# A change to a kernel

A Trainium2 kernel in raw Bass. Each change is traced through the code before it is run; then its result is given, and at the end why.

## The inputs

From the reference program:

~~~python
D_MODEL = 2048
BATCH = 1
SEQ = 256
DEPTH = 2
N_A_LAYERS = DEPTH // 2
N_B_LAYERS = DEPTH - N_A_LAYERS
MLA_HEADS = 16
Q_LORA = 512
KV_LORA = 512
QK_NOPE = 128
QK_ROPE = 64
QK_HEAD = QK_NOPE + QK_ROPE
V_HEAD = 128
MLA_WIDTH = MLA_HEADS * V_HEAD
A_IN_COLS = Q_LORA + KV_LORA + QK_ROPE + MLA_WIDTH
ROPE_THETA = 10000.0
Q_BLOCK = 128
DIL_GROUPS = ((128, 1), (512, 4), (2048, 16))
N_GROUPS = 3
DIL_HEADS = 16
DIL_HEAD_DIM = 128
DIL_WIDTH = DIL_HEADS * DIL_HEAD_DIM
B_Q_COLS = N_GROUPS * DIL_WIDTH
B_IN_COLS = B_Q_COLS + DIL_WIDTH
KV_SHARED_COLS = 2 * N_GROUPS * DIL_WIDTH
LOOKBACK = 128
BAND_BLK = 128
ALIBI_MAX = 8.0
EPS = 1e-6
NEG_INF = -1e30
kernel_name = "yoco_mla_dilated_alibi_hybrid"
_drawn_inputs = setup_inputs
def setup_inputs(seed: int = 0) -> dict:
    key = jax.random.key(seed)
    ks = jax.random.split(key, 20)
    f32 = jnp.float32
    def w(k, shape, fan_in):
        return jax.random.normal(k, shape, f32) * (fan_in ** -0.5)
    def gain(k, shape):
        return 1.0 + 0.02 * jax.random.normal(k, shape, f32)
    nA, nB = N_A_LAYERS, N_B_LAYERS
    return {
        "x": jax.random.normal(ks[0], (BATCH, SEQ, D_MODEL), f32),
        "a_ln": gain(ks[1], (nA, D_MODEL)),
        "a_w_in": w(ks[2], (nA, D_MODEL, A_IN_COLS), D_MODEL),
        "a_ln_q": gain(ks[3], (nA, Q_LORA)),
        "a_w_q_up": w(ks[4], (nA, Q_LORA, MLA_HEADS * QK_HEAD), Q_LORA),
        "a_ln_kv": gain(ks[5], (nA, KV_LORA)),
        "a_w_kv_up": w(ks[6], (nA, KV_LORA, MLA_HEADS * (QK_NOPE + V_HEAD)), KV_LORA),
        "a_q_norm": gain(ks[7], (nA, QK_HEAD)),
        "a_k_norm": gain(ks[8], (nA, QK_HEAD)),
        "a_w_o": w(ks[9], (nA, MLA_WIDTH, D_MODEL), MLA_WIDTH),
        "kv_ln": gain(ks[10], (D_MODEL,)),
        "kv_w": w(ks[11], (D_MODEL, KV_SHARED_COLS), D_MODEL),
        "kv_k_norm": gain(ks[12], (N_GROUPS, DIL_HEAD_DIM)),
        "b_ln": gain(ks[13], (nB, D_MODEL)),
        "b_w_in": w(ks[14], (nB, D_MODEL, B_IN_COLS), D_MODEL),
        "b_q_norm": gain(ks[15], (nB, N_GROUPS, DIL_HEAD_DIM)),
        "b_w_o": w(ks[16], (nB, DIL_WIDTH, D_MODEL), DIL_WIDTH),
    }
def setup_inputs(seed=0):
    import zlib
    import numpy as np
    out = dict(_drawn_inputs(seed))
    spreads = {}
    factors = {'a_ln': 8.0,
     'a_ln_q': 8.0,
     'a_ln_kv': 8.0,
     'a_q_norm': 8.0,
     'a_k_norm': 8.0,
     'kv_ln': 8.0,
     'kv_k_norm': 8.0,
     'b_ln': 8.0,
     'b_q_norm': 8.0}
    for name, (base, spread) in spreads.items():
        noise = np.random.default_rng([zlib.crc32(name.encode()), seed]).standard_normal(out[name].shape)
        drawn = base * np.exp(spread * noise) if base else spread * noise
        out[name] = __import__('jax').numpy.asarray(drawn.astype(out[name].dtype))
    for name, factor in factors.items():
        out[name] = (out[name] * factor).astype(out[name].dtype)
    return out
~~~

## The kernel

This version passes the check below. Parts that the changes do not touch are left out, as marked.

~~~python
from contextlib import ExitStack
import numpy as np
import concourse.bass as bass
from concourse import mybir
F32 = mybir.dt.float32
F32R = mybir.dt.float32r
ALU = mybir.AluOpType
ACT = mybir.ActivationFunctionType
AX_X = mybir.AxisListType.X
P = 128
HP = P // 2
SEQ = 256
D = 2048
KC = D // P
TILES = SEQ // P
HEADS = 16
PAIRS = HEADS // 2
LORA = 512
LC = LORA // P
ROPE = 64
# ... lines 21 to 27 left out
STEP = 2 * 512
SET_UPS = 2 + 2
MLA_STEPS = 8
Q_STEP = 2 * 384
# ... lines 32 to 39 stand in the diff
B_QUARTERS = B_STEPS // 2
MLA_FILL_0 = 3
OUT_A_FILL_0 = MLA_FILL_0 + 3 * PAIRS
B_FILL_0 = OUT_A_FILL_0 + 4
# ... lines 44 to 47 left out
Q01, K01, K2V0, V12, Q2GATE = range(5)
B_CHAINS = [(Q01, 3, 4), (K01, 7, 4), (K2V0, 11, 2), (Q2GATE, 19, 2)]
MLA_CHAIN_0 = 2
B_CHAIN_0 = MLA_CHAIN_0 + 2 * PAIRS
# ... lines 52 to 54 left out
UNITS = 4
# ... lines 56 to 63 left out
def mla_units(i, s, later):
    return [(i - back, back % 2, stage, s + 8 * (back - 1) - 3 - stage)
            for back in (2, 1) if back <= later
            for stage in (3, 2, 1, 0) if 0 <= s + 8 * (back - 1) - 3 - stage < UNITS]
def b_round(i, k):
# ... lines 69 to 74 stand in the diff
GAIN_COLS = {}
_at = 0
for _n, _w in (("a_ln", KC), ("kv_ln", KC), ("b_ln", KC), ("ln_q", LC), ("ln_kv", LC), ("q_nope", 1), ("k_nope", 1),
# ... lines 78 to 87 left out
    _at += _w
N_MLA_CONSTS = CONST_COLS["sin"][1]
# ... lines 90 to 96 stand in the diff
            return ctx.enter_context(nc.sbuf_tensor(name, shape, dt))
        def sem(name):
            return ctx.enter_context(nc.semaphore(name))
# ... lines 100 to 104 left out
        xa = split_pair("xa", [P, KC, SEQ])
# ... lines 106 to 111 left out
        k_per = sb("k_per", [P, TILES, ROPE])
        pe_sq = sb("pe_sq", [P, TILES, ROPE])
        pe_ss = sb("pe_ss", [P, TILES])
# ... lines 115 to 117 left out
        gate = sb("gate", [P, 2, TILES, 2 * P])
# ... lines 119 to 135 left out
        r_half = sb("r_half", [P, TILES])
# ... lines 137 to 140 left out
        acc = ctx.enter_context(nc.psum_tensor("acc", [P, 2, TILES, 512], F32))
        score = ctx.enter_context(nc.psum_tensor("score", [P, 512], F32))
# ... lines 143 to 160 left out
        k_pe = cst("k_pe").rearrange("p (t d) -> p t d", t=TILES)
# ... lines 162 to 200 left out
        slot_used = sem("slot_used")
# ... lines 202 to 217 left out
        rows_ready = sem("rows_ready")
        turn_full = sem("turn_full")
        turn_read = sem("turn_read")
        rot_step = sem("rot_step")
        pe_T_ready = sem("pe_T_ready")
        pe_turned = sem("pe_turned")
        pe_ready = sem("pe_ready")
        pe_sums = sem("pe_sums")
        pe_rotated = sem("pe_rotated")
        pe_squares = sem("pe_squares")
        v_act = sem("v_act")
        v_dve = sem("v_dve")
        tables = sem("tables")
        gate_tanh = sem("gate_tanh")
        gate_step = sem("gate_step")
        gate_done = sem("gate_done")
# ... lines 234 to 253 left out
        def _(sp):
            def load_x(m):
                sp.dma_start(x_two(m), xT[:, 2 * m:2 * m + 2]).then_inc(x_loaded[m], 16)
            def load(n, static_n, src, width):
                s = static_n % RING
                if static_n >= RING:
                    sp.wait_ge(lo_ready, step_count(n, static_n) - (RING - 1))
                sp.dma_start(raw[:, s, 0:width], src).then_inc(raw_full[s], 16)
            load_x(0)
            sp.dma_start(gain[:], gains).then_inc(gains_loaded, 16)
            load_x(1)
            for n in range(1, 2 * 8):
# ... lines 266 to 268 left out
                if n == 7:
                    sp.dma_start(ident[:], identity).then_inc(loaded, 16)
                    sp.dma_start(phase[:, 0:N_MLA_CONSTS], consts).then_inc(loaded, 16)
# ... lines 272 to 287 stand in the diff
            with sp.Fori(0, PAIRS) as i:
                for s in range(B_STEPS):
                    load((i, B_STEPS), B_0 + s, w_b[i, s], STEP)
# ... lines 291 to 293 left out
            for j in range(OUT_FILLS):
                for t, signal in enumerate((h_half, h_ready)):
                    sp.wait_ge(signal, OUT_FILLS + j + 1)
                    sp.dma_start(out_tok[:, t, 512 * j:512 * j + 512], h[:, t, 512 * j:512 * j + 512]).then_inc(stored, 16)
            sp.wait_ge(stored, 32 * OUT_FILLS)
        @block.gpsimd
        def _(pool):
# ... lines 301 to 340 left out
        def _(act):
            def highs(n, static_n, width=STEP, count=2):
                for k in range(count):
                    m = n + k if isinstance(n, int) else n
                    sn = static_n + k
                    s = sn % RING
                    if sn >= RING:
                        act.wait_ge(slot_used, step_count(m, sn) - (RING - 1))
                    if isinstance(m, int):
                        act.wait_ge(raw_full[s], 16 * (m // RING + 1))
                    else:
                        act.wait_ge(raw_full[s], m[0] * (16 * m[1] // RING) + 16 * (sn // RING + 1))
                    nc.scalar.activation(w[0][:, s, 0:width], raw[:, s, 0:width], ACT.Copy).then_inc(hi_ready, 1)
# ... lines 354 to 357 left out
            def stream_squares(j):
                act.wait_ge(h_ready, j + 1)
                for t in range(TILES):
                    last = nc.scalar.activation(rows[:, j % 2, t], h[:, t, 512 * j:512 * j + 512], ACT.Square,
                                                accum_out=h_ss[:, t, j:j + 1])
                last.then_inc(x_squares, 1)
            def stream_highs(dst, ln, m):
                act.wait_ge(h_turned, m + 1)
                for c in range(2):
                    last = nc.scalar.activation(dst[0][:, 2 * m + c], h_turned_to(m)[:, c], ACT.Copy,
                                                scale=gn(ln)[:, 2 * m + c:2 * m + c + 1])
# ... lines 369 to 372 left out
            def chain_squares(c, buf, steps, pair, width):
                act.wait_ge(slot_used, steps)
                nc.scalar.activation(rows[:, buf, :, 0:width], acc[:, pair, :, 0:width], ACT.Square)\
                    .then_inc(squares, 1)
# ... lines 377 to 383 left out
            def latent_highs(c, k):
                ln = gn("ln_kv" if c == 0 else "ln_q")
                act.wait_ge(turn_full, 2 * c + k + 1)
                for m in range(2):
                    last = nc.scalar.activation(lat[0][:, c, 2 * k + m], latent_bank(c, k)[:, m * SEQ:(m + 1) * SEQ],
                                                ACT.Copy, scale=ln[:, 2 * k + m:2 * k + m + 1])
                last.then_inc(lat_hi, 1)
# ... lines 391 to 402 left out
            act.dma_start(raw[:, 0, 0:STEP // 2], w_in[0, :, 0:STEP // 2]).then_inc(first_full, 16)
            act.dma_start(raw[:, 0, STEP // 2:STEP], w_in[0, :, STEP // 2:STEP]).then_inc(raw_full[0], 16)
# ... lines 405 to 410 left out
            nc.scalar.activation(half[:], half[:], ACT.Copy).then_inc(tables_loaded, 1)
            act.wait_ge(gains_loaded, 16)
            act.wait_ge(x_loaded[0], 16)
            nc.scalar.activation(xa[0][:, 0], x_chunk(0), ACT.Copy, scale=gn("a_ln")[:, 0:1]).then_inc(first_x_hi, 1)
            act.wait_ge(first_full, 16)
            nc.scalar.activation(w[0][:, 0, 0:STEP // 2], raw[:, 0, 0:STEP // 2], ACT.Copy).then_inc(first_hi, 1)
            nc.scalar.activation(xa[0][:, 1], x_chunk(1), ACT.Copy, scale=gn("a_ln")[:, 1:2]).then_inc(x_split, 1)
            act.wait_ge(raw_full[0], 16)
            nc.scalar.activation(w[0][:, 0, STEP // 2:STEP], raw[:, 0, STEP // 2:STEP], ACT.Copy).then_inc(hi_ready, 1)
            act.wait_ge(x_loaded[1], 16)
            nc.scalar.activation(xa[0][:, 2], x_chunk(2), ACT.Copy, scale=gn("a_ln")[:, 2:3]).then_inc(first_x_hi, 1)
            act.wait_ge(raw_full[1], 16)
            nc.scalar.activation(w[0][:, 1, 0:STEP // 2], raw[:, 1, 0:STEP // 2], ACT.Copy).then_inc(first_hi, 1)
            nc.scalar.activation(xa[0][:, 3], x_chunk(3), ACT.Copy, scale=gn("a_ln")[:, 3:4]).then_inc(x_split, 1)
            nc.scalar.activation(w[0][:, 1, STEP // 2:STEP], raw[:, 1, STEP // 2:STEP], ACT.Copy).then_inc(hi_ready, 1)
# ... lines 426 to 432 stand in the diff
                    token_squares(n - 7)
                if n == 11:
                    chain_squares(0, 0, 8, 0, LORA)
                if n == 12:
                    half_r(0)
                if n in (13, 14):
                    latent_highs(0, n - 13)
                if n == 15:
                    chain_squares(1, 1, 16, 1, LORA)
# ... lines 442 to 467 stand in the diff
            def mla_keys_turned(par, rnd):
                base = par * 768
# ... lines 470 to 481 left out
            def mla_attend(i, s, later):
                for pair, _, stage, u in mla_units(i, s, later):
                    if stage == 3:
                        unit_store(pair * UNITS + u, pair, u)
                    if stage == 1:
# ... lines 487 to 516 stand in the diff
                if k in H_SQUARES_AT:
                    stream_squares(H_SQUARES_AT.index(k))
# ... lines 519 to 524 left out
            def b_attend(i, s):
                if s == 1:
                    turned(b_round(i, 0), qT[:, 1024:1536], 512, q_gain[:, 2:3])
                for stage, u in b_units(s):
                    U = (i - 1) * UNITS + (B_UNIT_0 + u)
                    if stage == 3:
                        band_store((i - 1) * UNITS + u, i - 1, u)
                    if stage == 1:
                        if u:
                            act.wait_ge(out_made, (i - 1) * UNITS + u)
# ... lines 535 to 585 left out
            def turned_swapped(rnd, g):
                act.wait_ge(turn_full, rnd + 1)
                dst, src = (x.rearrange("p (a h k) -> p a h k", h=2, k=HP) for x in (kT[:, g * 512:(g + 1) * 512], turn[:]))
                for half in range(2):
                    last = nc.scalar.activation(dst[:, :, 1 - half], src[:, :, half], ACT.Copy,
                                                scale=gn("k_group")[:, g:g + 1])
# ... lines 592 to 609 left out
        def _(dve):
            def lows(n, static_n, width=STEP):
                s = static_n % RING
                dve.wait_ge(hi_ready, step_count(n, static_n) + 1)
                nc.vector.tensor_tensor(w[1][:, s, 0:width], raw[:, s, 0:width], w[0][:, s, 0:width].bitcast(F32),
                                        ALU.subtract).then_inc(lo_ready, 1)
# ... lines 616 to 624 left out
            def latent_lows(c, k):
                ln = gn("ln_kv" if c == 0 else "ln_q")
                dve.wait_ge(lat_hi, 2 * c + k + 1)
                for m in range(2):
                    last = nc.vector.scalar_tensor_tensor(
                        out=lat[1][:, c, 2 * k + m], in0=latent_bank(c, k)[:, m * SEQ:(m + 1) * SEQ],
                        scalar=ln[:, 2 * k + m:2 * k + m + 1], in1=lat[0][:, c, 2 * k + m].bitcast(F32),
                        op0=ALU.mult, op1=ALU.subtract)
                last.then_inc(turn_read, 1)
# ... lines 634 to 682 left out
            def band_mask(U, B, u, bias, iteration):
# ... lines 684 to 687 left out
                for rows_at, first in ((slice(0, HP), P), (slice(HP, P), 0)):
                    last = nc.vector.tensor_tensor_reduce(
                        out=prob[rows_at, u % 2, 0:BAND], in0=score[rows_at, first:first + BAND], in1=bias[rows_at],
                        scale=1.0, scalar=-3e38, op0=ALU.add, op1=ALU.max, accum_out=top[rows_at, u:u + 1])
# ... lines 692 to 695 left out
            def band_gate(U, u, g, gates_so_far):
                if u == 0:
                    dve.wait_ge(gate_done, gates_so_far)
                dve.wait_ge(den_ready, U + 1)
                nc.vector.tensor_scalar(og[:, u % 2], g, den_inv[:, u:u + 1], None, ALU.mult).then_inc(og_ready, 1)
# ... lines 701 to 711 left out
            def unit_out(U, u, g, gates_so_far):
                if u == 0:
                    dve.wait_ge(gate_done, gates_so_far)
                dve.wait_ge(den_ready, U + 1)
                if u >= 2:
                    dve.wait_ge(og_turned, U - 1)
                dve.wait_ge(pv_ready, U + 1)
                nc.vector.scalar_tensor_tensor(out=og[:, u % 2], in0=pv, scalar=den_inv[:, u:u + 1], in1=g,
                                               op0=ALU.mult, op1=ALU.mult).then_inc(og_ready, 1)
            def gates(k, dst, pair, col=0):
                dve.wait_ge(gate_tanh, k + 1)
                nc.vector.scalar_tensor_tensor(out=dst, in0=dst, scalar=1.0, in1=acc[:, pair, :, col:col + 256],
                                               op0=ALU.add, op1=ALU.mult).then_inc(gate_step, 1)
                dve.wait_ge(gate_step, k + 1)
                for t in range(TILES):
                    last = nc.vector.tensor_scalar(dst[:, t], dst[:, t], r_half[:, t:t + 1], None, ALU.mult)
                last.then_inc(gate_done, 1)
# ... lines 729 to 760 left out
            for m2, name in enumerate(("q_rope", "k_rope")):
# ... lines 762 to 767 left out
                last.then_inc(tables, 1)
            def rotate(which, src, dst, units, step):
                def table(m):
                    return ropes[:, which, m].rearrange("p (t u d) -> p t u d", t=TILES, u=1).broadcast_to([P, TILES, units, HALF])
                lo, hi = src[:, :, :, 0:HALF], src[:, :, :, HALF:ROPE]
                a, b = rot_a[:, :, 0:units], rot_b[:, :, 0:units]
                nc.vector.tensor_tensor(a[:, :, :, 0:HALF], lo, table(0), ALU.mult)
                nc.vector.tensor_tensor(b[:, :, :, 0:HALF], hi, table(3), ALU.mult)
                nc.vector.tensor_tensor(a[:, :, :, HALF:ROPE], hi, table(2), ALU.mult)
                nc.vector.tensor_tensor(b[:, :, :, HALF:ROPE], lo, table(1), ALU.mult).then_inc(rot_step, 1)
                dve.wait_ge(rot_step, step + 1)
                nc.vector.tensor_tensor(dst[:, :, :, 0:HALF], a[:, :, :, 0:HALF], b[:, :, :, 0:HALF], ALU.subtract)
                return nc.vector.tensor_tensor(dst[:, :, :, HALF:ROPE], a[:, :, :, HALF:ROPE], b[:, :, :, HALF:ROPE],
                                               ALU.add)
            def latent_rows(c):
# ... lines 783 to 789 stand in the diff
                if n == 12:
                    latent_rows(0)
                if n in (13, 14):
                    latent_lows(0, n - 13)
                if n == 15:
# ... lines 795 to 809 stand in the diff
                nc.vector.tensor_reduce(ss[:, 0, 0:4].rearrange("p (t u) -> p t u", t=TILES),
                                        rows[:, MLA_CHAIN_0 % 2, :, 0:256].rearrange("p t (u d) -> p t u d", u=2),
                                        AX_X, ALU.add).then_inc(sums, 1)
                dve.wait_ge(sums, c + 1)
                nc.vector.tensor_tensor(ss[:, 1, 0:4].rearrange("p (t u) -> p t u", t=TILES),
                                        ss[:, 0, 0:4].rearrange("p (t u) -> p t u", t=TILES),
                                        pe_ss[:].rearrange("p (t u) -> p t u", u=1).broadcast_to([P, TILES, 2]),
                                        ALU.add).then_inc(pe_sums, 1)
# ... lines 818 to 820 left out
            def mla_query_sums(i):
                c, buf = i * 2 + (MLA_CHAIN_0 + 1), (MLA_CHAIN_0 + 1) % 2
                dve.wait_ge(squares, c + 1)
                nc.vector.tensor_reduce(ss[:, 0, 0:4].rearrange("p (t u) -> p t u", t=TILES),
                                        rows[:, buf, :, 0:2 * QK].rearrange("p t (u d) -> p t u d", u=2),
                                        AX_X, ALU.add).then_inc(sums, 1)
                dve.wait_ge(sums, c + 1)
# ... lines 828 to 834 stand in the diff
                                        k_per[:].rearrange("p t (u d) -> p t u d", u=1)
# ... lines 836 to 842 stand in the diff
                dve.wait_ge(rot_step, i * 2 + 2)
                rope = rows[:, buf, :, 0:2 * QK].rearrange("p t (u d) -> p t u d", u=2)[:, :, :, P:QK]
                rotate(0, rope, rows[:, buf, :, 2 * QK:2 * QK + P].rearrange("p t (u d) -> p t u d", u=2), 2, i * 2 + 2)\
                    .then_inc(rows_ready, 1)
# ... lines 847 to 887 stand in the diff
                for t in range(TILES):
                    if h_0 and j == OUT_FILLS - 1 and not t:
                        dve.wait_ge(first_tile, 1)
                    else:
                        dve.wait_ge(slot_used, step_0 + OUT_FILL_END[j] + 1)
                    at = h[:, t, 512 * j:512 * j + 512]
# ... lines 894 to 900 stand in the diff
                    mla_query_rotate(PAIRS - 1)
                if k in OUT_FILL_END:
# ... lines 903 to 906 left out
                lows(OUT_A_0 + 4 + k, OUT_A_0 + 4 + k)
            def b_gates(i, s):
                for stage, u in b_units(s):
# ... lines 910 to 916 stand in the diff
                for stage, u in b_units(s):
                    U = (i - 1) * UNITS + (B_UNIT_0 + u)
# ... lines 919 to 922 left out
                    if stage == 0:
                        band_mask(U, (i - 1) * UNITS + u, u, alibi[:, u // 2, u % 2], i - 1)
            def b_rows(i, par, k):
                f, _, units = B_CHAINS[k]
# ... lines 927 to 933 stand in the diff
                for s in range(B_QUARTERS):
                    if attend:
# ... lines 936 to 949 left out
                    if s == 15:
                        dve.wait_ge(slot_used, i * B_STEPS + (B_0 + 32))
                        pair = (B_FILL_0 + par + V12) % 2
                        for dst, src, cols in band_values(pair, 1):
# ... lines 954 to 960 stand in the diff
            with dve.Fori(0, (PAIRS - 2) // 2) as t:
                b_pair(t * 2 + 2, 0, True)
# ... lines 963 to 973 left out
        def _(pe):
            def use_step(n, static_n):
                pe.wait_ge(lo_ready, step_count(n, static_n) + 1)
# ... lines 977 to 981 left out
            def project(n, static_n, count, pair, x, chunk_0, chunks, width, start, stop):
                for m in range(count):
                    slot = use_step(n + m if isinstance(n, int) else n, static_n + m)
                    for k in range(chunks):
                        first, final = m == 0 and k == 0, m == count - 1 and k == chunks - 1
                        for t in range(TILES):
                            last = three(acc[:, pair, t, 0:width],
                                         lambda a: x[a][:, chunk_0 + m * chunks + k, t * P:(t + 1) * P],
                                         lambda b: w[b][:, slot, k * width:(k + 1) * width],
                                         start and first, stop and final)
                    last.then_inc(slot_used, 1)
# ... lines 993 to 1038 left out
            for n in range(2):
# ... lines 1040 to 1054 left out
                last.then_inc(slot_used, 1)
# ... lines 1056 to 1065 left out
            slot = use_step(n, n)
            pe.wait_ge(rows_ready, 1)
            for c in range(KC):
# ... lines 1069 to 1074 stand in the diff
            for t in range(TILES):
# ... lines 1076 to 1081 stand in the diff
                for h in range(2):
                    for t in range(TILES):
                        nc.tensor.transpose(turn[:, h * SEQ + t * P:h * SEQ + (t + 1) * P],
# ... lines 1085 to 1089 left out
            def mla_score(U, par, u):
# ... lines 1091 to 1095 left out
                at = h * SEQ + t * P
# ... lines 1097 to 1104 left out
            def mla_attend(i, par, s, later):
                for pair, back, stage, u in mla_units(i, s, later):
                    rnd = mla_prob_round(i if back else i - 1, u)
                    U = pair * UNITS + u
                    if stage == 3:
                        unit_turn_out(U, u)
                    if stage == 2:
                        unit_pv(U, u, rnd, mla_values((par + back) % 2, u))
                    if stage == 1:
                        unit_turn(U, u, rnd, mla_keys_of(u))
                    if stage == 0:
                        if u == 0:
                            pe.wait_ge(turn_read, mla_round(i, 1))
# ... lines 1118 to 1144 stand in the diff
                    if s == 3:
                        mla_turn(i * 2 + MLA_CHAIN_0, MLA_CHAIN_0 % 2, mla_round(i, 1) if later else 4, og_bank, P, 2 * P)
# ... lines 1147 to 1155 stand in the diff
                    if q == 0:
                        if j >= 2:
# ... lines 1158 to 1169 left out
                        if final and (k, t) == (1, 0):
                            last.then_inc(first_tile, 1)
                    last.then_inc(slot_used, 1)
                    attend(at)
# ... lines 1174 to 1183 stand in the diff
                if u:
                    pe.wait_ge(mask_done, U)
# ... lines 1186 to 1210 left out
            def b_turn(i, k, rnd, blocks):
                pe.wait_ge(rows_ready, i * 4 + (B_CHAIN_0 + k + 1))
                buf = (B_CHAIN_0 + k) % 2
                turn_rows(rnd, [(rows[:, buf, t, (blocks + h) * P:(blocks + h + 1) * P], h * SEQ + t * P)
                                for h in range(2) for t in range(TILES)])
            def b_attend(i, s):
                if s == 1:
                    b_turn(i - 1, 3, b_round(i, 0), 0)
                for stage, u in b_units(s):
                    U = (i - 1) * UNITS + (B_UNIT_0 + u)
# ... lines 1221 to 1228 left out
            def accumulator_read(i, f, later_pair):
                rows = i * 4 + B_CHAIN_0
                if f == Q01 and later_pair:
                    pe.wait_ge(v_act, i * 2 + PAIRS)
# ... lines 1233 to 1239 stand in the diff
                    pe.wait_ge(rows_ready, rows + 1)
                elif f == V12:
                    pe.wait_ge(rows_ready, rows + 2)
                else:
                    pe.wait_ge(rows_ready, rows + 3)
# ... lines 1245 to 1272 left out
            def b_last(at):
                if at in B_LAST_SLOTS:
# ... lines 1275 to 1281 stand in the diff
    return w.reshape(k // (chunks * P), chunks, P, n).transpose(0, 2, 1, 3).reshape(k // (chunks * P), P, chunks * n)
def constants():
# ... lines 1284 to 1288 left out
    at = tok.reshape(TILES, P)
# ... lines 1290 to 1303 left out
def kernel(**inputs):
# ... lines 1305 to 1307 left out
    xT = a["x"][0].T.reshape(KC, P, SEQ).transpose(1, 0, 2)
    w_a = a["a_w_in"][0]
    lat, pe_cols, gate_cols = w_a[:, 0:2 * LORA], w_a[:, 2 * LORA:2 * LORA + ROPE], w_a[:, 2 * LORA + ROPE:]
    w_in = np.concatenate([slots(lat[:, LORA:], 2), slots(lat[:, 0:LORA], 2)])
# ... lines 1312 to 1318 stand in the diff
        fills = [slots(w[:, 512 * j:512 * j + 512], 2) for j in range(OUT_FILLS)]
        return np.stack([fills[j][q] for j, q in OUT_ORDER]).reshape(OUT_STEPS // 8, 8, P, STEP)
# ... lines 1321 to 1332 left out
    w_b = np.stack(pairs)
    def col(x, n):
        return x.reshape(n, P).T
    gains = np.concatenate([
        col(a["a_ln"][0], KC), col(a["kv_ln"], KC), col(a["b_ln"][0], KC), col(a["a_ln_q"][0], LC),
        col(a["a_ln_kv"][0], LC), col(a["a_q_norm"][0][0:P], 1), col(a["a_k_norm"][0][0:P], 1),
        col(a["kv_k_norm"], GROUPS), col(a["b_q_norm"][0], GROUPS),
        np.broadcast_to(a["a_q_norm"][0][P:], (P, ROPE)), np.broadcast_to(a["a_k_norm"][0][P:], (P, ROPE))], axis=1)
# ... lines 1341 to 1347 stand in the diff
    args = [nc.dram_tensor(k, x.shape, mybir.dt.from_np(x.dtype), kind="ExternalInput").ap()
            for k, x in arrays.items()]
    args.append(nc.dram_tensor("out_tok", (P, TILES, D), F32, kind="ExternalOutput").ap())
# ... lines 1351 to 1355 left out
~~~

## The check

Each version is built for the chip and then run in the instruction-level simulator with its race detector on. The run must end, and the outputs must be finite and agree with the reference within bounds. A version can fail by a data race, a semaphore race, a deadlock, NaN or inf, wrong values, a read of memory that it has not written, or a refusal by the build. The simulator fills memory that was never written with NaN and refuses most reads of bytes that still belong to an earlier tile.

## Change 1, to the kernel above

~~~diff
--- before.py
+++ after.py
@@ -32,8 +32,12 @@
 B_STEPS = 40
 OUT_STEPS = 32
 IN_STEPS = 2 * 8 + 1
-MLA_0 = IN_STEPS
-OUT_A_0 = MLA_0 + MLA_STEPS * PAIRS
+FIRST_GATES = 2
+MLA_0 = IN_STEPS + FIRST_GATES
+LAST_STEPS = MLA_STEPS - FIRST_GATES
+OUT_A_0 = MLA_0 + MLA_STEPS * (PAIRS - 1) + LAST_STEPS
+GATE_FILLS = PAIRS // 2
+KEYS_QUERIES, GATES = range(2)
 B_0 = OUT_A_0 + OUT_STEPS
 OUT_B_0 = B_0 + B_STEPS * PAIRS
 LAST = OUT_B_0 + OUT_STEPS
@@ -69,6 +73,8 @@
     return i * 10 + (B_ROUND_0 - 5) + k
 def b_units(s):
     return [(stage, s - 2 - stage) for stage in (3, 2, 1, 0) if 0 <= s - 2 - stage < UNITS]
+def after_pairs(k):
+    return (PAIRS - 1, 1, LAST_STEPS + k) if k < FIRST_GATES else (PAIRS, 0, k - FIRST_GATES)
 B_LAST_SLOTS = [0, 1, 3, 5, 7, 9, 11, 12, 13]
 def token_order():
     return np.arange(SEQ).reshape(HP, 2, TILES).transpose(2, 1, 0).reshape(-1)
@@ -90,7 +96,7 @@
 BAND = SEQ + P
 N_PHASE = 2 * TILES * BAND
 assert _at <= N_PHASE
-def build_program(nc, xT, x_later, x_tok, identity, consts, alibis, gains, w_in, w_pe, w_kv, w_gate, w_q, w_out_a, w_b, w_out_b, out_tok):
+def build_program(nc, xT, x_later, x_tok, identity, consts, alibis, gains, w_in, w_pe, w_kv, w_gate_first, w_gate, w_q, w_out_a, w_b, w_out_b, out_tok):
     ctx = ExitStack()
     with ctx:
         def sb(name, shape, dt=F32):
@@ -272,16 +278,22 @@
                 if 7 <= n < 7 + 2 * TILES:
                     sp.dma_start(tok_parts[n - 7], x_tok[n - 7]).then_inc(tok_loaded[n - 7], 16)
             load(16, 16, w_pe, KC * ROPE)
+            for n in range(IN_STEPS, MLA_0):
+                load(n, n, w_gate_first[n - IN_STEPS], STEP)
             for m in range(2 * TILES):
                 sp.wait_ge(tok_squares, m + 1)
                 sp.dma_start(tok_parts[m], x_later[m]).then_inc(res_loaded, 16)
-            with sp.Fori(0, PAIRS) as i:
-                for k in range(2):
-                    load((i, MLA_STEPS), MLA_0 + k, w_kv[i, k], STEP)
-                for k in range(4):
-                    load((i, MLA_STEPS), MLA_0 + 2 + k, w_gate[i, k], STEP)
-                for k in range(2):
-                    load((i, MLA_STEPS), MLA_0 + 6 + k, w_q[i, k], Q_STEP)
+            def mla_pair(i, steps):
+                for s in range(steps):
+                    if s < 2:
+                        load((i, MLA_STEPS), MLA_0 + s, w_kv[i, s], STEP)
+                    elif s in (4, 5):
+                        load((i, MLA_STEPS), MLA_0 + s, w_q[i, s - 4], Q_STEP)
+                    else:
+                        load((i, MLA_STEPS), MLA_0 + s, w_gate[i, s - 2 if s < 4 else s - 4], STEP)
+            with sp.Fori(0, PAIRS - 1) as i:
+                mla_pair(i, MLA_STEPS)
+            mla_pair(PAIRS - 1, LAST_STEPS)
             with sp.Fori(0, OUT_STEPS // 8) as j:
                 for q in range(8):
                     load((j, 8), OUT_A_0 + q, w_out_a[j, q], STEP)
@@ -426,7 +438,7 @@
             for n in range(2, 4):
                 x_highs(n)
                 highs(n, n, count=1)
-            for n in range(IN_STEPS):
+            for n in range(MLA_0):
                 if n + 4 < 8:
                     x_highs(n + 4)
                 if 7 <= n < 7 + 2 * TILES:
@@ -442,26 +454,33 @@
                 if n == 16:
                     act.wait_ge(slot_used, IN_STEPS)
                     nc.scalar.activation(pe_T, acc[0:ROPE, 0, 0, 0:SEQ], ACT.Copy).then_inc(pe_T_ready, 1)
+                if n == MLA_0 - 1:
+                    latent_highs(1, 0)
+                    latent_highs(1, 1)
+                    act.wait_ge(pe_turned, 1)
+                    for t in range(TILES):
+                        last = nc.scalar.activation(k_pe[:, t], score[:, t * ROPE:(t + 1) * ROPE], ACT.Copy,
+                                                    scale=r[:, t:t + 1])
+                    last.then_inc(pe_ready, 1)
+                    for t in range(TILES):
+                        last = nc.scalar.activation(pe_sq[:, t], score[:, t * ROPE:(t + 1) * ROPE], ACT.Square,
+                                                    scale=r[:, t:t + 1], accum_out=pe_ss[:, t:t + 1])
+                    last.then_inc(pe_squares, 1)
                 highs(n + 4, n + 4, KC * ROPE if n + 4 == 16 else STEP, count=1)
-            latent_highs(1, 0)
-            latent_highs(1, 1)
-            act.wait_ge(pe_turned, 1)
-            for t in range(TILES):
-                last = nc.scalar.activation(k_pe[:, t], score[:, t * ROPE:(t + 1) * ROPE], ACT.Copy,
-                                            scale=r[:, t:t + 1])
-            last.then_inc(pe_ready, 1)
-            for t in range(TILES):
-                last = nc.scalar.activation(pe_sq[:, t], score[:, t * ROPE:(t + 1) * ROPE], ACT.Square,
-                                            scale=r[:, t:t + 1], accum_out=pe_ss[:, t:t + 1])
-            last.then_inc(pe_squares, 1)
             def gate_tanhs(steps, par, pair, col=0):
                 act.wait_ge(slot_used, steps)
                 for t in range(TILES):
                     last = nc.scalar.activation(gate[:, par, t], acc[:, pair, t, col:col + 2 * P], ACT.Tanh,
                                                 scale=r_half[:, t:t + 1])
                 last.then_inc(gate_tanh, 1)
+            def mla_gate_tanhs(i):
+                act.wait_ge(slot_used, i * MLA_STEPS + (MLA_0 + 4))
+                for t in range(TILES):
+                    last = nc.scalar.activation(gate[:, :, t], acc[:, GATES, t].rearrange("p (r d) -> p r d", r=2),
+                                                ACT.Tanh, scale=r_half[:, t:t + 1])
+                last.then_inc(gate_tanh, 1)
             def mla_keys(i, par):
-                pair = (par + MLA_FILL_0) % 2
+                pair = KEYS_QUERIES
                 chain_squares(i * 2 + MLA_CHAIN_0, MLA_CHAIN_0 % 2, i * MLA_STEPS + (MLA_0 + 2), pair, 2 * P)
                 nc.scalar.activation(v[:, par * 512:par * 512 + 512].rearrange("p (t d) -> p t d", t=TILES),
                                      acc[:, pair, :, 2 * P:4 * P], ACT.Copy).then_inc(v_act, 1)
@@ -487,30 +506,33 @@
                         unit_turned(mla_prob_round(i, u), u, mla_keys_of(u))
                     if stage == 0:
                         unit_exp(pair * UNITS + u, u, mla_keys_of(u))
-            def mla_pair(i, par, later):
-                for s in range(MLA_STEPS):
+            def mla_pair(i, par, later, steps=MLA_STEPS):
+                for s in range(steps):
                     if s == 1:
                         mla_keys(i, par)
-                    if s == 7:
-                        chain_squares(i * 2 + (MLA_CHAIN_0 + 1), (MLA_CHAIN_0 + 1) % 2, i * MLA_STEPS + (MLA_0 + 8),
-                                      (par + MLA_FILL_0 + 2) % 2, 384)
+                    if s == 5:
+                        chain_squares(i * 2 + (MLA_CHAIN_0 + 1), (MLA_CHAIN_0 + 1) % 2, i * MLA_STEPS + (MLA_0 + 6),
+                                      KEYS_QUERIES, 384)
                     if s == 2 and later:
                         mla_queries_turned(1 - par, mla_round(i, 0))
                     if s == 3:
                         mla_keys_turned(par, mla_round(i, 1) if later else 4)
                     mla_attend(i, s, later)
-                    if s == 5:
-                        gate_tanhs(i * MLA_STEPS + (MLA_0 + 6), par, (par + MLA_FILL_0 + 1) % 2)
-                    highs((i, MLA_STEPS), MLA_0 + 4 + s, Q_STEP if s in (2, 3) else STEP, count=1)
+                    if s == 3 and par:
+                        mla_gate_tanhs(i)
+                    highs((i, MLA_STEPS), MLA_0 + 4 + s, Q_STEP if s < 2 else STEP, count=1)
             mla_pair(0, 0, 0)
             mla_pair(1, 1, 1)
-            with act.Fori(0, (PAIRS - 2) // 2) as t:
+            with act.Fori(0, (PAIRS - 4) // 2) as t:
                 mla_pair(t * 2 + 2, 0, 2)
                 mla_pair(t * 2 + 3, 1, 2)
+            mla_pair(PAIRS - 2, 0, 2)
+            mla_pair(PAIRS - 1, 1, 2, LAST_STEPS)
             for k in range(OUT_STEPS):
                 if k == 2:
                     mla_queries_turned(1, mla_round(PAIRS, 0))
-                mla_attend(PAIRS, k, 2)
+                i, _, s = after_pairs(k)
+                mla_attend(i, s, 2)
                 if k == 10:
                     act.wait_ge(mask_done, UNITS * PAIRS)
                     act.dma_start(phase[:], alibis).then_inc(loaded, 16)
@@ -783,7 +805,7 @@
                 dve.wait_ge(rms_ready, c + 1)
                 nc.vector.tensor_tensor(rows[:, c], acc[:, c], rms[:, 0:TILES].rearrange("p (t d) -> p t d", d=1)
                                         .broadcast_to([P, TILES, LORA]), ALU.mult).then_inc(rows_ready, 1)
-            for n in range(9, IN_STEPS):
+            for n in range(9, MLA_0):
                 if n == 11:
                     token_mean()
                     chain_sums(0, 0, 1, LORA, 0)
@@ -795,15 +817,16 @@
                     chain_sums(1, 1, 1, LORA, 0)
                 if n == 16:
                     latent_rows(1)
+                if n == MLA_0 - 1:
+                    latent_lows(1, 0)
+                    latent_lows(1, 1)
+                    dve.wait_ge(pe_ready, 1)
+                    dve.wait_ge(tables, 5)
+                    pe4 = k_pe.rearrange("p t (u d) -> p t u d", u=1)
+                    rotate(1, pe4, k_per[:].rearrange("p t (u d) -> p t u d", u=1), 1, 0).then_inc(pe_rotated, 1)
+                    dve.wait_ge(pe_rotated, 1)
+                    dve.wait_ge(pe_squares, 1)
                 lows(n + 4, n + 4, KC * ROPE if n + 4 == 16 else STEP)
-            latent_lows(1, 0)
-            latent_lows(1, 1)
-            dve.wait_ge(pe_ready, 1)
-            dve.wait_ge(tables, 5)
-            pe4 = k_pe.rearrange("p t (u d) -> p t u d", u=1)
-            rotate(1, pe4, k_per[:].rearrange("p t (u d) -> p t u d", u=1), 1, 0).then_inc(pe_rotated, 1)
-            dve.wait_ge(pe_rotated, 1)
-            dve.wait_ge(pe_squares, 1)
             def mla_key_sums(i):
                 c = i * 2 + MLA_CHAIN_0
                 dve.wait_ge(squares, c + 1)
@@ -828,7 +851,7 @@
                 nc.vector.tensor_scalar(ms[:, 0:4], ss[:, 0, 0:4], 1.0 / QK, EPS, ALU.mult, ALU.add)\
                     .then_inc(means, 1)
             def mla_key_rows(i, par):
-                c, pair, buf = i * 2 + MLA_CHAIN_0, (par + MLA_FILL_0) % 2, MLA_CHAIN_0 % 2
+                c, pair, buf = i * 2 + MLA_CHAIN_0, KEYS_QUERIES, MLA_CHAIN_0 % 2
                 dve.wait_ge(v_act, i + 1)
                 chain_rows(c, buf, pair, 2, P)
                 nc.vector.tensor_tensor(rows[:, buf, :, 256:384].rearrange("p t (u d) -> p t u d", u=2),
@@ -836,7 +859,7 @@
                                         .broadcast_to([P, TILES, 2, ROPE]),
                                         rms_of(2, ROPE), ALU.mult).then_inc(rows_ready, 1)
             def mla_query_rows(i, par):
-                c, pair, buf = i * 2 + (MLA_CHAIN_0 + 1), (par + MLA_FILL_0 + 2) % 2, (MLA_CHAIN_0 + 1) % 2
+                c, pair, buf = i * 2 + (MLA_CHAIN_0 + 1), KEYS_QUERIES, (MLA_CHAIN_0 + 1) % 2
                 chain_rows(c, buf, pair, 2, QK).then_inc(rot_step, 1)
             def mla_query_rotate(i):
                 buf = (MLA_CHAIN_0 + 1) % 2
@@ -847,41 +870,52 @@
             def mla_mask(i, u):
                 n = mla_keys_of(u)
                 unit_mask(i * UNITS + u, u, causal[:, SEQ - n:SEQ], n)
-            def mla_out(i, par, u):
-                unit_out(i * UNITS + u, u, gate[:, par, u % 2, (u // 2) * P:(u // 2 + 1) * P], i + 1)
-            def mla_attend(i, par, s, later):
+            def mla_out(i, par, u, gates_so_far):
+                unit_out(i * UNITS + u, u, gate[:, par, u % 2, (u // 2) * P:(u // 2 + 1) * P], gates_so_far)
+            def mla_gates(fill):
+                dve.wait_ge(gate_tanh, fill + 1)
+                nc.vector.scalar_tensor_tensor(out=gate[:], in0=gate[:], scalar=1.0,
+                                               in1=acc[:, GATES].rearrange("p t (r d) -> p r t d", r=2),
+                                               op0=ALU.add, op1=ALU.mult).then_inc(gate_step, 1)
+                dve.wait_ge(gate_step, fill + 1)
+                for t in range(TILES):
+                    last = nc.vector.tensor_scalar(gate[:, :, t], gate[:, :, t], r_half[:, t:t + 1], None, ALU.mult)
+                last.then_inc(gate_done, 1)
+            def mla_attend(i, par, s, later, fill):
                 for pair, back, stage, u in mla_units(i, s, later):
                     if stage == 3:
                         unit_low(pair * UNITS + u, pair, u)
                     if stage == 2:
-                        mla_out(pair, (par + back) % 2, u)
+                        mla_out(pair, (par + back) % 2, u, fill + par)
                     if stage == 1:
                         unit_den(pair * UNITS + u, u)
                     if stage == 0:
                         mla_mask(pair, u)
-            def mla_pair(i, par, later):
-                for s in range(MLA_STEPS):
+            def mla_pair(i, par, later, fill, steps=MLA_STEPS):
+                for s in range(steps):
                     if s == 2:
                         mla_key_rows(i, par)
-                        lows((i, MLA_STEPS), MLA_0 + 5)
-                    mla_attend(i, par, s, later)
-                    if s == 0 and later:
-                        mla_query_rows(i - 1, 1 - par)
-                        lows((i, MLA_STEPS), MLA_0 + 3)
-                        mla_query_rotate(i - 1)
+                        lows((i, MLA_STEPS), MLA_0 + 5, Q_STEP)
+                    if s == 4 and par:
+                        mla_gates(fill)
+                    mla_attend(i, par, s, later, fill)
                     if s == 1:
                         mla_key_sums(i)
                     if s == 6:
-                        gates(i, gate[:, par], (par + MLA_FILL_0 + 1) % 2)
-                    if s == 7:
+                        mla_query_rows(i, par)
+                        lows((i, MLA_STEPS), MLA_0 + 9)
+                        mla_query_rotate(i)
+                    if s == 5:
                         mla_query_sums(i)
                     elif s != 1:
-                        lows((i, MLA_STEPS), MLA_0 + 4 + s, Q_STEP if s in (2, 3) else STEP)
-            mla_pair(0, 0, 0)
-            mla_pair(1, 1, 1)
-            with dve.Fori(0, (PAIRS - 2) // 2) as t:
-                mla_pair(t * 2 + 2, 0, 2)
-                mla_pair(t * 2 + 3, 1, 2)
+                        lows((i, MLA_STEPS), MLA_0 + 4 + s, Q_STEP if s == 0 else STEP)
+            mla_pair(0, 0, 0, 0)
+            mla_pair(1, 1, 1, 0)
+            with dve.Fori(0, (PAIRS - 4) // 2) as t:
+                mla_pair(t * 2 + 2, 0, 2, t + 1)
+                mla_pair(t * 2 + 3, 1, 2, t + 1)
+            mla_pair(PAIRS - 2, 0, 2, GATE_FILLS - 1)
+            mla_pair(PAIRS - 1, 1, 2, GATE_FILLS - 1, LAST_STEPS)
             def add_stream(j, step_0, fill_0, h_0):
                 if not h_0 and j == 0:
                     dve.wait_ge(res_loaded, 16 * 2 * TILES)
@@ -894,7 +928,8 @@
                     nc.vector.tensor_tensor(at, acc[:, (fill_0 + j) % 2, t], at, ALU.add)\
                         .then_inc((h_half, h_ready)[t], 1)
             for k in range(OUT_STEPS):
-                mla_attend(PAIRS, 0, k, 2)
+                i, par, s = after_pairs(k)
+                mla_attend(i, par, s, 2, i // 2)
                 if k == 0:
                     mla_query_rows(PAIRS - 1, 1)
                     lows(OUT_A_0 + 3, OUT_A_0 + 3)
@@ -910,7 +945,7 @@
                     if stage == 1:
                         U = (i - 1) * UNITS + (B_UNIT_0 + u)
                         unit_den(U, u)
-                        band_gate(U, u, gate[:, 0, u % 2, (u // 2) * P:(u // 2 + 1) * P], i + PAIRS)
+                        band_gate(U, u, gate[:, 0, u % 2, (u // 2) * P:(u // 2 + 1) * P], i + GATE_FILLS)
             def b_attend(i, s, par_before):
                 if s == 0:
                     b_rows(i - 1, par_before, 3)
@@ -927,7 +962,7 @@
                 if f == K2V0:
                     dve.wait_ge(v_act, i * 2 + (PAIRS + 1))
                 if f == Q2GATE:
-                    dve.wait_ge(gate_tanh, i + (PAIRS + 1))
+                    dve.wait_ge(gate_tanh, i + (GATE_FILLS + 1))
                 chain_rows(i * 4 + (B_CHAIN_0 + k), (B_CHAIN_0 + k) % 2, (B_FILL_0 + par + f) % 2, units, P)\
                     .then_inc(rows_ready, 1)
             def b_pair(i, par, attend):
@@ -954,7 +989,7 @@
                             last = nc.vector.tensor_scalar(dst, acc[src, pair, 1, cols], r[src, 1:2], None, ALU.mult)
                         last.then_inc(v_dve, 1)
                     if s == 19:
-                        gates(i + PAIRS, gate[:, 0], (B_FILL_0 + par + Q2GATE) % 2, 2 * P)
+                        gates(i + GATE_FILLS, gate[:, 0], (B_FILL_0 + par + Q2GATE) % 2, 2 * P)
                     lows((i, B_STEPS), B_0 + 5 + 2 * s)
             b_pair(0, 0, False)
             b_pair(1, 1, True)
@@ -1069,6 +1104,10 @@
                 last = three(acc[0:ROPE, 0, 0, 0:SEQ], lambda a: w[a][:, slot, c * ROPE:(c + 1) * ROPE],
                              lambda b: xa[b][:, c], c == 0, c == KC - 1)
             last.then_inc(slot_used, 1)
+            def mla_gate(n, static_n, g):
+                project(n, static_n, 1, GATES, xa, 2 * (g % 8), 2, 512, g % 8 == 0, g % 8 == 7)
+            pe.wait_ge(rows_ready, 2)
+            mla_gate(IN_STEPS, IN_STEPS, 0)
             latent_turn(1, 0)
             latent_turn(1, 1)
             pe.wait_ge(pe_T_ready, 1)
@@ -1076,6 +1115,7 @@
                 last = nc.tensor.transpose(score[:, t * ROPE:(t + 1) * ROPE], pe_T[:, t * P:(t + 1) * P],
                                            ident[0:ROPE, 0:ROPE])
             last.then_inc(pe_turned, 1)
+            mla_gate(IN_STEPS + 1, IN_STEPS + 1, 1)
             def mla_turn(c, buf, rnd, rope_bank, head_step, rope_0):
                 pe.wait_ge(rows_ready, c + 1)
                 pe.wait_ge(turn_read, rnd)
@@ -1118,27 +1158,22 @@
                         mla_score(U, (par + back) % 2, u)
             def mla_queries_turned(i, par, rnd):
                 mla_turn((i - 1) * 2 + (MLA_CHAIN_0 + 1), (MLA_CHAIN_0 + 1) % 2, rnd, pv_bank, QK, 2 * QK)
-            def mla_pair(i, par, later):
+            def mla_pair(i, par, later, steps=MLA_STEPS):
                 n = (i, MLA_STEPS)
-                fill = par + MLA_FILL_0
-                for s in range(MLA_STEPS):
-                    if s == 0:
-                        if later:
-                            pe.wait_ge(gate_step, i)
-                        else:
-                            pe.wait_ge(rows_ready, 2)
-                    if s == 2:
-                        if later:
-                            pe.wait_ge(rot_step, i * 2)
-                    if s == 6:
+                for s in range(steps):
+                    if s == 0 and later:
+                        pe.wait_ge(rot_step, i * 2)
+                    if s == 4:
                         pe.wait_ge(rows_ready, i * 2 + (MLA_CHAIN_0 + 1))
                         pe.wait_ge(v_act, i + 1)
+                    if s == 6 and par:
+                        pe.wait_ge(gate_step, i // 2 + 1)
                     if s < 2:
-                        project(n, MLA_0 + s, 1, fill % 2, latents[0], 2 * s, 2, 512, s == 0, s == 1)
-                    elif s < 6:
-                        project(n, MLA_0 + s, 1, (fill + 1) % 2, xa, 4 * (s - 2), 4, 256, s == 2, s == 5)
+                        project(n, MLA_0 + s, 1, KEYS_QUERIES, latents[0], 2 * s, 2, 512, s == 0, s == 1)
+                    elif s in (4, 5):
+                        project(n, MLA_0 + s, 1, KEYS_QUERIES, latents[1], 2 * (s - 4), 2, 384, s == 4, s == 5)
                     else:
-                        project(n, MLA_0 + s, 1, fill % 2, latents[1], 2 * (s - 6), 2, 384, s == 6, s == 7)
+                        mla_gate(n, MLA_0 + s, 4 * i + (s if s < 4 else s - 2))
                     if s == 2 and later:
                         mla_queries_turned(i, par, mla_round(i, 0))
                     mla_attend(i, par, s, later)
@@ -1147,9 +1182,11 @@
             latents = [tuple(x[:, c] for x in lat) for c in range(2)]
             mla_pair(0, 0, 0)
             mla_pair(1, 1, 1)
-            for t in range((PAIRS - 2) // 2):
+            for t in range((PAIRS - 4) // 2):
                 mla_pair(t * 2 + 2, 0, 2)
                 mla_pair(t * 2 + 3, 1, 2)
+            mla_pair(PAIRS - 2, 0, 2)
+            mla_pair(PAIRS - 1, 1, 2, LAST_STEPS)
             def out_projection(step_0, fill_0, before, h_0, units, attend):
                 for at, (j, q) in enumerate(OUT_ORDER):
                     n = fill_0 + j
@@ -1174,10 +1211,11 @@
             def mla_last(at):
                 if at == 2:
                     mla_queries_turned(PAIRS, 0, mla_round(PAIRS, 0))
-                mla_attend(PAIRS, 0, at, 2)
+                i, par, s = after_pairs(at)
+                mla_attend(i, par, s, 2)
                 if at in H_TURNED_AT:
                     stream_turned(H_TURNED_AT.index(at))
-            out_projection(OUT_A_0, OUT_A_FILL_0, [[(gate_step, PAIRS)], [(rows_ready, B_CHAIN_0)]], 0, 0, mla_last)
+            out_projection(OUT_A_0, OUT_A_FILL_0, [[(gate_step, GATE_FILLS)], [(rows_ready, B_CHAIN_0)]], 0, 0, mla_last)
             B_X = {Q01: xb, K01: xa, K2V0: xa, V12: xa, Q2GATE: xb}
             def b_score(U, u):
                 h, t = u // 2, u % 2
@@ -1233,7 +1271,7 @@
                     pe.wait_ge(v_dve, i)
                 elif f == K01 and later_pair:
                     pe.wait_ge(rows_ready, rows)
-                    pe.wait_ge(gate_step, i + PAIRS)
+                    pe.wait_ge(gate_step, i + GATE_FILLS)
                 elif f in (Q01, K01):
                     pe.wait_ge(h_ready, 3 + f)
                 elif f == K2V0:
@@ -1275,7 +1313,7 @@
                     b_attend(PAIRS, B_LAST_SLOTS.index(at))
             out_projection(OUT_B_0, OUT_B_FILL_0,
                            [[(v_act, 3 * PAIRS), (v_dve, PAIRS)],
-                            [(rows_ready, B_CHAIN_0 + 4 * PAIRS), (gate_step, 2 * PAIRS)]],
+                            [(rows_ready, B_CHAIN_0 + 4 * PAIRS), (gate_step, PAIRS + GATE_FILLS)]],
                            OUT_FILLS, B_UNIT_0, b_last)
 def slots(w, chunks):
     k, n = w.shape
@@ -1312,7 +1350,9 @@
     w_pe = slots(pe_cols, KC)[0]
     kv_up = a["a_w_kv_up"][0].reshape(LORA, PAIRS, 2, 2, P).transpose(0, 1, 3, 2, 4)
     w_kv = np.stack([slots(kv_up[:, i].reshape(LORA, 512), 2) for i in range(PAIRS)])
-    w_gate = np.stack([slots(gate_cols[:, i * 256:(i + 1) * 256], 4) for i in range(PAIRS)])
+    gate_steps = np.concatenate([slots(gate_cols[:, i * 512:(i + 1) * 512], 2) for i in range(GATE_FILLS)])
+    w_gate_first = gate_steps[0:FIRST_GATES]
+    w_gate = np.concatenate([gate_steps[FIRST_GATES:], gate_steps[0:FIRST_GATES]]).reshape(PAIRS, 4, P, STEP)
     q_up = a["a_w_q_up"][0].reshape(LORA, PAIRS, 2 * QK)
     w_q = np.stack([slots(q_up[:, i], 2) for i in range(PAIRS)])
     def out_slots(w):
@@ -1341,7 +1381,7 @@
     x_tok, x_later = (x.reshape(TILES, P, 2, D // 2).transpose(0, 2, 1, 3).reshape(2 * TILES, P, D // 2)
                       for x in (a["x"][0], a["x"][0][token_order()]))
     arrays = {"xT": xT, "x_later": x_later, "x_tok": x_tok, **constants(), "gains": gains, "w_in": w_in, "w_pe": w_pe, "w_kv": w_kv,
-              "w_gate": w_gate, "w_q": w_q, "w_out_a": out_slots(a["a_w_o"][0]), "w_b": w_b,
+              "w_gate_first": w_gate_first, "w_gate": w_gate, "w_q": w_q, "w_out_a": out_slots(a["a_w_o"][0]), "w_b": w_b,
               "w_out_b": out_slots(a["b_w_o"][0])}
     arrays = {f"in_{k}": np.ascontiguousarray(x) for k, x in arrays.items()}
     nc = bacc.Bacc("TRN2", target_bir_lowering=False, num_devices=1)
~~~

### Trace

1. The diff, hunk by hunk.
 - Constants: MLA_0 17→19, LAST_STEPS=6, GATE_FILLS=4, KEYS_QUERIES=0, GATES=1, `after_pairs`.
 - SP: two `w_gate_first` loads, then the pair order kv, gate, q, gate.
 - ACT: head loop to 19, late-latent block moved in, `mla_gate_tanhs` over both `gate` halves, query squares at s=5, pairs re-split, tail through `after_pairs`.
 - DVE: the same moves, `mla_gates`, query rows at s=6, gate counts.
 - PE: two early gate steps, new waits (`rot_step`, `gate_step`), tail through `after_pairs`.
 - B phase: gate counts use GATE_FILLS.
 - Host: `w_gate_first` and `w_gate` are packed 2 chunks by 512 columns.

2. Step numbers. OUT_A_0 = 19+8*7+6 = 81, and before it was 17+64 = 81, so the later ring slots do not move. SP loads 17 and 18, then `w_gate[i, s-2]` for s=2,3 and `w_gate[i, s-4]` for s=6,7. On the host, `w_gate[i,k]` is gate step 2+4i+k. PE uses g = 4i+2, 4i+3, 4i+4, 4i+5. Pair 0 gives 2..5, pair 1 gives 6..9, pair 7 gives 30,31 and stops. The start flag falls at g%8==0 and stop at 7. The contents agree.

3. Highs and lows. ACT's head reaches step 22, and pair s handles MLA_0+4+s. Q_STEP at s<2 is steps +4,+5, the q loads. DVE's order is +4 (s=0), +5 and +6 (s=2), +7, +8 (s=4), +9 and +10 (s=6), +11. In pair 7 the last is +8 = step 83. Then k=0 does OUT_A_0+3 = 84 and 85. None is skipped or doubled.

4. Accumulator reuse. The first gate step writes pair 1 after `pe.wait_ge(rows_ready, 2)`, which follows the q-latent read. Pair 0 is free after `pe_T_ready`. Is `rot_step >= 2i` right for a later pair? The k_pe rotation gives 1, query rows of pair 0 give 2, its rotation 3, and query rows of pair 1 give 4. So 2i is exactly the last read of acc pair 0 by pair i-1. Queries at s=4 wait for key rows 2i+3 and `v_act` i+1. The next gate fill at s=6 of an odd pair waits `gate_step` i//2+1, made by DVE at s=4. Output fill 27 is in pair 1 and waits `gate_step` 4; fill 28 waits `rows_ready` 18. These close.

5. Gate buffer. Can the tanh at s=3 of pair 3 overwrite gates that pair 1 still needs? Unit 3 of pair 1 is multiplied on DVE at s=0 of pair 3. PE turns that output at s=1 (stage 3), so it must already have the multiplied result, and only then projects s=2,3. ACT waits `slot_used` MLA_0+4+8i. Closed for the printed schedule. Counts: pair 0's output needs fill+par = 0+1 = 1, pair 1's 1+0 = 1, pair 6's 3+1 = 4, pair 7's 4+0 = 4. The views `p (r d)` and `p t (r d) -> p r t d` have three free dims at most and one PSUM input each, which is legal.

6. The tail schedule. `after_pairs(0)` = (7,1,6), `(1)` = (7,1,7), `(2)` = (8,0,0), `(3)` = (8,0,1), `(4)` = (8,0,2). In the pair body the query turn stands at `if s == 2 and later`. In the tail PE keeps `if at == 2: mla_queries_turned(PAIRS, 0, ...)` and ACT keeps `if k == 2`. That is now s=0 of pair 8, two steps earlier against the units. What is live there?

7. Units from `u = s + 8*(back-1) - 3 - stage`. At at=1 (i=7, s=7), back=1: stage 3 u=1, stage 2 u=2, stage 1 u=3, all of pair 6. At at=2 (i=8, s=0), back=2: stage 3 u=2, stage 2 u=3. At at=3: stage 3 u=3. So pair 6 still has unit 2's output unturned and unit 3's PV product not made when the query turn begins.

8. The shared bank. `mla_queries_turned` passes `pv_bank` as the rope bank, while `unit_pv` writes `pv` and DVE's `unit_out` reads `in0=pv`. The rope part of two heads by 256 tokens takes 256 fp32 columns of `pv_bank`, on all 128 partitions. The Trainium skill's PSUM page gives the bank as 512 fp32 values and makes a TensorE write with a VectorE or ScalarE access of one bank and quadrant a collision, even at different addresses.

9. First pair of accesses: PE's rope transposes at at=2 against DVE's read of `pv` for unit 2 of pair 6 (U=26), done on DVE at k=1. `mla_turn` opens with `rows_ready` 18 and `turn_read` of round (8,0). `rows_ready` 18 comes from DVE's `mla_query_rotate(PAIRS - 1)` at k=0, after unit 1's output but before unit 2's. `turn_read` is complete once ACT has taken unit 3's turned probabilities at its k=1, which needs no result of `unit_out` for unit 2. The `lo_ready` wait of step 83 was met by DVE at s=4 of pair 7. PE's turn of unit 2's output, which needs `og_ready`, comes after in `mla_attend(8,0,...)`. Nothing printed orders this read before the write.

10. Second pair: directly after the query turn, at=2 runs stage 2 for unit 3, and `unit_pv` overwrites `pv`. Its round is `mla_prob_round(i if back else i - 1, u)` with back=0, so round (7,3), older than the query round. ACT's read of the rope in `pv_bank` belongs to `mla_round(PAIRS, 0)`. The only shown wait beyond that round is `pe.wait_ge(turn_read, mla_round(i, 1))` at stage 0, u==0, and that stands at at=5. So the PV matmul can write to `pv_bank` while ACT has not copied the rope columns from the same bank.

11. Could an unseen line close both? The rest of `mla_turn` and the body of `unit_pv` are left out. `mla_turn` receives no unit number, and both waits it is shown to need precede its transposes. In the pair body, s=0 and s=1 turn the outputs of units 2 and 3 first, so PE has both `og_ready` results before s=2, and no further wait was needed. The steady pairs keep that order; only the tail lost it.

12. Remaining places. B's counts: `gates(i + GATE_FILLS)`, `gate_tanh` i+5, final `gate_step` 12 = 8+4 agree. ACT and DVE never wait on each other in a circle around s=3..6: tanh needs PE step s=3, gates need tanh, PE s=6 needs gates. No hang follows.

13. Weighing: packing, ring steps, counts and gate reuse hold. The query turn left at output step 2 uses `pv_bank` between unit 2's read and unit 3's product of pair 6. Two unordered overlaps follow; the DVE read against the PE transposes comes first, with corrupted rope values only a consequence. A data race is forecast; a pass would need an unseen wait in `mla_turn` and another in `unit_pv`.

Verdict before the run: it fails with a data race (chance of passing: 10 in 100).

### Result

The version was refused by the build.

~~~text
AssertionError: scalar_tensor_tensor: in1 lowers to [[2048, 128], [256, 2], [512, 2], [1, 256]], which has 3 free dimensions of more than one element; the compiler back end takes at most two besides the partition dimension (contiguous dimensions merge: slice or rearrange the operand so that they do, or issue one scalar_tensor_tensor per outer index) (the compiler back end: "ScalarTensorTensor instruction requires 2D or 3D inputs")
  line 631, in build_program: @block.vector
  line 913, in _: mla_pair(1, 1, 1, 0)
  line 900, in mla_pair: mla_gates(fill)
  line 877, in mla_gates: nc.vector.scalar_tensor_tensor(out=gate[:], in0=gate[:], scalar=1.0,
~~~

## Trying a fix

The message shows `in1` of `mla_gates` lowering to `[256, 2], [512, 2], [1, 256]`: three free dimensions where at most two are accepted. The change's rearrange of `acc[:, GATES]` puts halves (step 256) outside token tiles (step 512), so nothing merges; step 5 wrongly called this view legal. `gate[:]` itself is contiguous. One instruction per `t` has `gate[:, :, t]` with two free dimensions and one contiguous 512-column read; only the last may increment `gate_step`, keeping its counts. The neighbouring `tensor_scalar` and `mla_gate_tanhs` are already split by `t`. The build stopped before the fault of steps 6 to 11 could show. It is mended too: step 2 of pair 8 is now output step 4, so both query turns move from 2 to 4.

~~~diff
--- before.py
+++ after.py
@@ -530,5 +530,5 @@
             mla_pair(PAIRS - 1, 1, 2, LAST_STEPS)
             for k in range(OUT_STEPS):
-                if k == 2:
+                if k == FIRST_GATES + 2:
                     mla_queries_turned(1, mla_round(PAIRS, 0))
                 i, _, s = after_pairs(k)
@@ -875,7 +875,9 @@
             def mla_gates(fill):
                 dve.wait_ge(gate_tanh, fill + 1)
-                nc.vector.scalar_tensor_tensor(out=gate[:], in0=gate[:], scalar=1.0,
-                                               in1=acc[:, GATES].rearrange("p t (r d) -> p r t d", r=2),
-                                               op0=ALU.add, op1=ALU.mult).then_inc(gate_step, 1)
+                for t in range(TILES):
+                    last = nc.vector.scalar_tensor_tensor(out=gate[:, :, t], in0=gate[:, :, t], scalar=1.0,
+                                                          in1=acc[:, GATES, t].rearrange("p (r d) -> p r d", r=2),
+                                                          op0=ALU.add, op1=ALU.mult)
+                last.then_inc(gate_step, 1)
                 dve.wait_ge(gate_step, fill + 1)
                 for t in range(TILES):
@@ -1210,5 +1212,5 @@
                     attend(at)
             def mla_last(at):
-                if at == 2:
+                if at == FIRST_GATES + 2:
                     mla_queries_turned(PAIRS, 0, mla_round(PAIRS, 0))
                 i, par, s = after_pairs(at)
~~~

Each gate instruction now has at most two free dimensions, and `gate_step` still rises once per fill. At output step 4 the query turn follows pair 6's last PV product and output turn, as in the steady pairs, and precedes pair 7's first score at step 5. The risk is in the tail: pair 7's units now run through step 11, two steps later than before the change, and the banks and steps of `stream_turned` are not printed. A pass is somewhat likelier than not. Chance of passing: 60 in 100.

The patched version passed the check.

The run confirms that the patched version builds and passes; it was not run on a chip. The patch cures the refusal and keeps the change, giving up only the single `scalar_tensor_tensor` per fill for one per token tile. The try calls the early query turn "the fault of steps 6 to 11", but no run showed a race there, and the two edits from 2 to 4 were not tested alone.

## Why change 1 failed

The deciding rule comes from the message: free dimensions count after contiguous ones merge, and `scalar_tensor_tensor` takes at most two of more than one element. Before the change, `gates` handled one half of `gate` at a time: its `acc[:, pair, :, col:col+256]` has only the token tile and a run of 256 columns. Taking both halves in one instruction added the third dimension.

On a chip. The build refuses this version, so no program exists and nothing reaches a chip.

The trace in hindsight. Step 5 went wrong. It wrote that the views "have three free dims at most and one PSUM input each, which is legal", without a rule for this instruction that allows three. Its count of PSUM inputs holds; writing out the steps of `in1` and merging them would have shown that nothing merges after the permutation.

Steps 6 to 10 raised a separate suspicion, the query turn left at `if at == 2:` and `if k == 2:`. The unit arithmetic of step 7 recounts correctly. The patched version turns at 4, which is (8, 2) and matches `if s == 2 and later:` in the pair body. No run shows whether 2 would race. Step 13 ranked this race first, yet a refusal by the build precedes any run.

To carry over. When a change widens a `scalar_tensor_tensor` or gives it another view of an operand, write out each operand's [step, count] list, merge what is contiguous, and check that at most two free dimensions of more than one element remain.
